# A change to a kernel

A Trainium2 kernel in raw Bass. Each change is traced through the code before it is run; then its result is given, and at the end why.

## The inputs

From the reference program:

~~~python
D_MODEL = 1024
BATCH = 1
SEQ = 1024
DEPTH = 2
DEC_BATCH = 8
DEC_SEQ = 8
PAST_LEN = 256
PAGE_SIZE = 128
N_HEADS_A = 8
HEAD_DIM = 64
WIDTH_A = N_HEADS_A * HEAD_DIM
N_GROUPS_B = 8
GROUP_DIM = 64
WIDTH_B = N_GROUPS_B * GROUP_DIM
CHUNK = 128
Q_BLOCK = 128
EPS = 1e-6
IN_COLS = 4 * WIDTH_A + N_HEADS_A + 3 * WIDTH_B + 2 * D_MODEL
kernel_name = "fox_gmlp_gated_hybrid_step"
_drawn_inputs = setup_inputs
def setup_inputs(seed: int = 0) -> dict:
    key = jax.random.key(seed)
    ks = jax.random.split(key, 20)
    n_pages = PAST_LEN // PAGE_SIZE
    n_used = DEC_BATCH * n_pages
    n_pool = n_used + n_used // 4
    f32 = jnp.float32
    nrm = lambda k, shape, s: jax.random.normal(k, shape, f32) * s
    page_table = jax.random.permutation(ks[0], n_pool)[:n_used].reshape(DEC_BATCH, n_pages).astype(jnp.int32)
    return {
        "x_prompt": nrm(ks[1], (BATCH, SEQ, D_MODEL), 1.0),
        "x_sample": nrm(ks[2], (DEC_BATCH, DEC_SEQ, D_MODEL), 1.0),
        "cache_k": nrm(ks[3], (DEPTH, n_pool, PAGE_SIZE, N_HEADS_A, HEAD_DIM), 1.0),
        "cache_v": nrm(ks[4], (DEPTH, n_pool, PAGE_SIZE, N_HEADS_A, HEAD_DIM), 1.0),
        "cache_logf": jax.nn.log_sigmoid(3.0 + nrm(ks[5], (DEPTH, n_pool, PAGE_SIZE, N_HEADS_A), 1.0)),
        "page_table": page_table,
        "norm_g": 1.0 + nrm(ks[6], (DEPTH, D_MODEL), 0.05),
        "w_in": nrm(ks[7], (DEPTH, D_MODEL, IN_COLS), D_MODEL ** -0.5),
        "b_forget": 3.0 + nrm(ks[8], (DEPTH, N_HEADS_A), 0.5),
        "q_norm_g": 1.0 + nrm(ks[9], (DEPTH, HEAD_DIM), 0.05),
        "k_norm_g": 1.0 + nrm(ks[10], (DEPTH, HEAD_DIM), 0.05),
        "v_norm_g": 1.0 + nrm(ks[11], (DEPTH, WIDTH_B), 0.05),
        "w_s": nrm(ks[12], (DEPTH, N_GROUPS_B, CHUNK, CHUNK), CHUNK ** -0.5),
        "b_s": 1.0 + nrm(ks[13], (DEPTH, N_GROUPS_B, CHUNK), 0.1),
        "w_proj_a": nrm(ks[14], (DEPTH, WIDTH_A, D_MODEL), WIDTH_A ** -0.5),
        "w_proj_b": nrm(ks[15], (DEPTH, WIDTH_B, D_MODEL), WIDTH_B ** -0.5),
        "w_out": nrm(ks[16], (DEPTH, D_MODEL, D_MODEL), D_MODEL ** -0.5),
    }
def setup_inputs(seed=0):
    import zlib
    import numpy as np
    out = dict(_drawn_inputs(seed))
    spreads = {}
    factors = {'cache_logf': 3.064, 'q_norm_g': 8.0}
    for name, (base, spread) in spreads.items():
        noise = np.random.default_rng([zlib.crc32(name.encode()), seed]).standard_normal(out[name].shape)
        drawn = base * np.exp(spread * noise) if base else spread * noise
        out[name] = __import__('jax').numpy.asarray(drawn.astype(out[name].dtype))
    for name, factor in factors.items():
        out[name] = (out[name] * factor).astype(out[name].dtype)
    return out
~~~

## The kernel

This version passes the check below. Parts that the changes do not touch are left out, as marked.

~~~python
import concourse.bass as bass
from concourse import mybir
from contextlib import ExitStack
F32 = mybir.dt.float32
F32R = mybir.dt.float32r
I32 = mybir.dt.int32
ALU = mybir.AluOpType
ACT = mybir.ActivationFunctionType
AX = mybir.AxisListType
P = 128
D = 1024
KT = D // P
SEQ, DEPTH, DB, DT, PAST = 1024, 2, 8, 8, 256
NS_TOK = DB * DT
NTOK = SEQ + NS_TOK
H, HD = 8, 64
WA = H * HD
PAIRS = H // 2
NT = SEQ // P + 1
# ... lines 20 to 22 left out
N_POOL, NPG = 20, PAST // P
EPS = 1e-6
C_Q, C_K, C_V, C_GA = 0, WA, 2 * WA, 3 * WA
C_F = 4 * WA
C_U = C_F + H
C_VB, C_GB = C_U + WA, C_U + 2 * WA
C_MA = C_U + 3 * WA
C_MB = C_MA + D
IN_COLS = C_MB + D
NEG = -float(2.0 ** 100)
GC = 0.044715
# ... lines 34 to 39 stand in the diff
    def __call__(self, name, shape, dt=F32):
        n = 4
        for s in shape[1:]:
            n *= s
        t = self.nc.alloc_sbuf_tensor_at(f"{self.tag}_{name}", shape, dt, offset=self.at)
        self.at += (n + 31) // 32 * 32
        return t
# ... lines 47 to 51 left out
        last = nc.tensor.matmul(out, sl, mh, start=False, stop=stop and i == n - 1)
# ... lines 53 to 55 left out
def shared_weights(nc, g):
    A = Region(nc, "aw", g.at_w)
    g.a_whi, g.a_wlo = A("whi", [P, KT, WID], F32R), A("wlo", [P, KT, WID], F32R)
# ... lines 59 to 61 left out
    B = Region(nc, "bw", g.b_at - 4 * 4096)
    g.b_whi, g.b_wlo = B("whi", [P, 4, 512], F32R), B("wlo", [P, 4, 512], F32R)
    M = Region(nc, "mw", g.me_at)
    g.m_whi, g.m_wlo = M("whi", [P, 6, 512], F32R), M("wlo", [P, 6, 512], F32R)
    g.o_w = Region(nc, "ow", g.b_at - 4 * 4096)("w", [P, 2 * KT, 2, 512], F32R)
# ... lines 67 to 69 left out
def first_tile(nc, g, t, out, ks):
    r = slice(t * P, (t + 1) * P)
    for k in ks:
        last = three(nc, out[:, 0:WID], [(g.h_hi[:, k, r], g.h_lo[:, k, r], g.a_whi[:, k, :], g.a_wlo[:, k, :])],
                     k == 0, k == KT - 1)
    return last
def all_through(eng, g):
    eng.wait_ge(g.pe_through, g.phases)
    eng.wait_ge(g.act_through, g.phases)
# ... lines 79 to 84 stand in the diff
                 src[:, 0:3 * WA].rearrange("p (s n) -> p s n", s=3)[:, :, p * P:(p + 1) * P]).then_inc(done, 16)
    sp.dma_start(out[:, 3 * P:WID], src[:, C_F:C_F + H]).then_inc(done, 16)
def x_rows(g, t):
    return row(g.xp2, t) if t < PT_ else g.xs2[:, :]
def rows_phase(nc, g, norm_g):
    R = Region(nc, "in", g.b_at)
    S = g.sem("i", 0)
    z_first = g.sem("a", 0)("z")
    NX, NR = 4, 4
# ... lines 94 to 100 left out
    assert R.at <= g.end, (R.tag, R.at, g.end)
# ... lines 102 to 105 left out
    made, gains_in, consts, w_hi, w_lo = S("made"), S("gains"), S("consts"), S("whi"), S("wlo")
# ... lines 107 to 157 left out
    def _(pool):
# ... lines 159 to 162 left out
        nc.gpsimd.affine_select(out=g.ident[:, :], in_=g.ident[:, :], compare_op=ALU.not_equal, fill=1.0,
                                base=0, pattern=[[-1, P]], channel_multiplier=1).then_inc(made, 1)
        nc.gpsimd.affine_select(out=mask[:, :], in_=mask[:, :], compare_op=ALU.is_ge, fill=NEG,
                                base=0, pattern=[[-1, P]], channel_multiplier=1).then_inc(made, 1)
# ... lines 167 to 232 left out
def output_phase(nc, l, g):
    R = Region(nc, "wo", g.free_rows + 2880)
    S = g.sem("w", l)
    FIRST, NX, NW, NST = 4, 4, 16, 4
# ... lines 237 to 242 left out
    R.at = g.b_at - 4 * 4096 + NW * 4096
    sqj = R("sqj", [P, D])
    ss, ms, rs, ex = R("ss", [P, 2]), R("ms", [P, 2]), R("rs", [P, 2]), R("ex", [P, 1])
    stage, stage_a = R("stage", [P, NST, 512]), R("stagea", [P, 4, WID])
    assert R.at <= g.end, (R.tag, R.at, g.end)
    a_whi, a_wlo = g.a_whi, g.a_wlo
# ... lines 249 to 254 left out
    aw_in, aw_hi, aw_lo = [S(f"aw{i}") for i in range(4)], S("awhi"), S("awlo")
    m_hi, m_lo, y_ps, y_ready = S("mhi"), S("mlo"), S("yps"), S("yready")
    ss_r, ms_r, rs_r, hn_r, tr_r, h_hi, h_lo, own = (S("ss"), S("ms"), S("rs"), S("hn"), S("tr"), S("hhi"),
                                                    S("hlo"), S("own"))
    normed = l + 1 < DEPTH
    z_first = g.sem("a", l + 1)("z") if normed else None
# ... lines 261 to 270 left out
    def _(sp):
        def load(t):
            if t >= NX:
                sp.wait_ge(y_out[t % NX], 16 * (t // NX))
                if normed:
# ... lines 276 to 278 left out
        for u in range(PRE_OUT, NW):
# ... lines 280 to 283 left out
                         .rearrange("a p n -> (a p) n")).then_inc(w_in[slot(u)], 16)
            if u == 7 and normed:
# ... lines 286 to 300 stand in the diff
    @block.scalar
    def _(act):
        def split_w(u):
            if u >= PRE_OUT:
                act.wait_ge(w_in[slot(u)], 16 * ((u - PRE_OUT) // NST + 1))
                nc.scalar.activation(whi[:, u, :], stage[:, slot(u), :], ACT.Copy).then_inc(w_hi, 1)
        def evac(t):
            act.wait_ge(tr_r, t + 1)
            for b in range(2):
                nc.scalar.activation(g.h_hi[:, 4 * b:4 * b + 4, t * P:t * P + ROWS[t]],
                                     hps[b][:, :].rearrange("p (k r) -> p k r", k=4)[:, :, 0:ROWS[t]],
                                     ACT.Copy).then_inc(h_hi, 1)
# ... lines 313 to 315 left out
        for t in range(FIRST, NT):
            r = slice(t * P, t * P + ROWS[t])
            nc.scalar.activation(g.h_hi[:, :, r], g.m[:, :, r], ACT.Copy, scale=0.5).then_inc(m_hi, 1)
        if not normed:
            return
        for t in range(NT):
            act.wait_ge(y_ready, t + 1)
            if t:
                act.wait_ge(ss_r, t)
                if t >= 2:
# ... lines 326 to 336 stand in the diff
    def _(pool):
        all_through(pool, g)
        g.sem.clear(pool)
        nc.gpsimd.memset(ex[:, :], -0.5).then_inc(own, 1)
        pool.wait_ge(own, 1)
        for u in range(PRE_OUT, NW, 2):
            pool.wait_ge(w_hi, u - PRE_OUT + 1)
            nc.gpsimd.tensor_tensor(wlo[:, u, :], stage[:, slot(u), :], whi[:, u, :].bitcast(F32),
                                    ALU.subtract).then_inc(w_lo_p, 1)
        if not normed:
            return
        for t in range(NT):
            pool.wait_ge(ms_r, t + 1)
            if t >= 2:
# ... lines 351 to 360 stand in the diff
        def split_w(u):
            if u >= PRE_OUT:
                dve.wait_ge(w_hi, u - PRE_OUT + 1)
                nc.vector.tensor_tensor(wlo[:, u, :], stage[:, slot(u), :], whi[:, u, :].bitcast(F32),
                                        ALU.subtract).then_inc(w_lo_v, 1)
        def evac(t):
            for b in range(2):
                r = slice(t * P, t * P + ROWS[t])
                dve.wait_ge(h_hi, 2 * t + b + 1)
                nc.vector.tensor_tensor(g.h_lo[:, 4 * b:4 * b + 4, r],
                                        hps[b][:, :].rearrange("p (k r) -> p k r", k=4)[:, :, 0:ROWS[t]],
                                        g.h_hi[:, 4 * b:4 * b + 4, r].bitcast(F32),
                                        ALU.subtract).then_inc(h_lo, 1)
# ... lines 374 to 376 left out
        for t in range(FIRST, NT):
            r = slice(t * P, t * P + ROWS[t])
            dve.wait_ge(m_hi, t - FIRST + 1)
            nc.vector.scalar_tensor_tensor(g.h_lo[:, :, r], g.m[:, :, r], 0.5, g.h_hi[:, :, r].bitcast(F32),
                                           ALU.mult, ALU.subtract).then_inc(m_lo, 1)
# ... lines 382 to 409 left out
    def _(pe):
# ... lines 411 to 419 left out
        def unit(t, half, k, out):
            r = slice(t * P, t * P + ROWS[t])
            u = half * KT + k
            return three(nc, out[0:ROWS[t], :], [(g.h_hi[:, k, r], g.h_lo[:, k, r], whi[:, u, :], wlo[:, u, :])],
                         k == 0, k == KT - 1)
        g.sem.cleared(pe)
        for k in range(KT):
            if k < PRE_OUT:
                pe.wait_ge(*g.out_units[k])
            wait_split(pe, k)
            pe.wait_ge(g.head_lo, k + 1)
            for t in range(FIRST):
                unit(t, 0, k, yps0[t])
        for t in range(NT):
            if t >= FIRST:
                pe.wait_ge(m_lo, t - FIRST + 1)
                pe.wait_ge(y_ready, t - FIRST + 1)
# ... lines 437 to 447 left out
        if normed:
            pe.wait_ge(aw_lo, KT)
# ... lines 450 to 457 left out
NHEAD = 3
FB = 2 * KT
NF = 4
class Filler:
# ... lines 462 to 464 left out
        self.at = 0
        self.split = 0
        self.open = False
# ... lines 468 to 473 left out
    def read(self, left):
        while len(self.unread) > left:
            f = self.unread.pop(0)
            self.plan.append(("E", f))
            self.unsaved.append(f)
# ... lines 479 to 481 left out
    def half(self):
        if self.at == len(self.pieces):
            return
        b, c, half = self.pieces[self.at]
        if half == 0:
            self.read(1)
        self.plan.append(("P", b, c, half))
        self.at += 1
        self.open = half == 0
        if half:
            self.spill(0)
            self.unread.append(3 * b + c)
            if c == 2:
                self.weights(2 * b + 2 + NF)
    def chunk(self):
        self.half()
        self.half()
    def before_z(self):
        if self.open:
            self.half()
        self.read(0)
    def end(self):
        while self.at < len(self.pieces):
            self.half()
        self.read(0)
        self.spill(0)
def attention_plan():
    plan = []
    fill = Filler(plan)
    for t in range(NT):
# ... lines 512 to 514 left out
        if t >= 3:
            fill.weights(min(t - 2, NF))
    plan += [("F",)]
# ... lines 518 to 529 stand in the diff
    plan += [("S", 0, 2)]
    fill.half()
    fill.read(0)
    plan += [("S", 0, 3)]
    fill.half()
    fill.half()
    after = {}
# ... lines 537 to 546 left out
        at = [3, 5, 7, 9, 11, 13, 15, 17, 19]
# ... lines 548 to 582 left out
def attention_phase(nc, l, g):
    plan = attention_plan()
    R = Region(nc, "at", g.free_attention)
    S = g.sem("a", l)
    NW, NST, NTH = KT, 4, 3
# ... lines 588 to 590 left out
    R.at = g.at_w + 2 * KT * WID * 4
# ... lines 592 to 596 left out
    qk, k_lo = R("qk", [P, NHEAD, 2, SEQ], F32R), R("klo", [P, NHEAD, SEQ], F32R)
# ... lines 598 to 613 left out
    ones = prob[0:H, SEQ:2 * SEQ]
    order, chunk_at, nchunk = {}, {}, 0
    count = {}
    for s in plan:
        order[s] = count.get(s[0], 0)
        count[s[0]] = order[s] + 1
# ... lines 620 to 668 left out
        first, last = sorted(((2 * p) % NHEAD, (2 * p + 1) % NHEAD))
# ... lines 670 to 755 left out
        last = count["Z"]
# ... lines 757 to 873 left out
    def _(pool):
        own = [0]
        def link(ins):
            own[0] += 1
            ins.then_inc(pool_own, 1)
            pool.wait_ge(pool_own, own[0])
# ... lines 880 to 922 left out
    normed = set()
# ... lines 924 to 934 left out
    def _(dve):
        own = [0]
        def link(ins):
            own[0] += 1
            ins.then_inc(dve_own, 1)
            dve.wait_ge(dve_own, own[0])
# ... lines 941 to 1167 left out
def spatial_phase(nc, l, g):
    R = Region(nc, "sg", g.b_at)
    S = g.sem("s", l)
    NST = 3
    stage = R("stage", [P, NST, 512])
    assert R.at == g.b_at + 6144
# ... lines 1174 to 1176 left out
    vh, vl = R("vh", [P, 2, WA], F32R), R("vl", [P, 2, WA], F32R)
    ws = R("ws", [P, H, P])
    w_hi_s, w_lo_s = R("wshi", [P, H, P], F32R), R("wslo", [P, H, P], F32R)
    g2, gvb = R("g2", [P, WA]), R("gvb", [P, WA])
    sqv, thv = R("sqv", [P, WA]), R("thv", [P, WA])
    vs = R("vs", [64, WA])
    bs = R("bs", [P, PAIRS, P])
    wb, wbT = R("wb", [64, H, 64]), R("wbT", [64, H, 64])
    ss, ms, rs, ex = (R(x, [P, 1]) for x in ("ss", "ms", "rs", "ex"))
    assert R.at <= g.end - 4480, (R.at, g.end)
# ... lines 1187 to 1192 stand in the diff
    pt_in, l_in = S("pt"), S("lp")
    cst, cst2, ws_in, wb_z, ws_m, ws_ps, ws_hi, ws_lo, wb_ps, wb_r = (S(x) for x in (
# ... lines 1195 to 1201 stand in the diff
        all_through(sp, g)
        sp.dma_start(ws[:, :, :], g.w_s[bass.ds(l, 1), :, :, :].rearrange("a g t s -> t (a g) s")).then_inc(ws_in, 16)
        sp.dma_start(gvb[:, :], g.v_norm_g[bass.ds(l, 1), :].to_broadcast([P, WA])).then_inc(cst, 16)
        for p in range(PAIRS):
            for hh in range(2):
                sp.dma_start(bs[HD * hh:HD * hh + HD, p, :],
                             g.b_s[bass.ds(l, 1), 2 * p + hh, :].to_broadcast([HD, P])).then_inc(cst, 16)
        sp.dma_start(g.pages[:, :], g.page_table[:, :]).then_inc(pt_in, 16)
        sp.wait_ge(wb_z, 1)
        for b in range(DB):
            sp.dma_start(wb[DT * b:DT * b + DT, :, DT * b:DT * b + DT],
                         g.w_s[bass.ds(l, 1), :, 0:DT, 0:DT].rearrange("a g t s -> t (a g) s")).then_inc(cst2, 16)
        for u in range(PRE_BRANCH):
            if u >= NST:
                sp.wait_ge(w_lo, u - NST + 1)
# ... lines 1217 to 1219 left out
        for b in range(DB):
            for i in range(NPG):
                at = sp.value_load(g.pages[0:1, NPG * b + i:NPG * b + i + 1], min_val=0, max_val=N_POOL - 1)
                sp.dma_start(g.lp[:, i, b * H:(b + 1) * H],
                             g.cache_logf[bass.ds(l, 1), bass.ds(at, 1), :, :]
                             .rearrange("a c p n -> (a c p) n")).then_inc(l_in, 16)
        for t in range(NT):
# ... lines 1227 to 1229 left out
            sp.wait_ge(g_r, t + 1)
# ... lines 1231 to 1233 left out
        sp.wait_ge(l_in, 16 * DB * NPG)
        sp.sem_inc(g.sp_through, 1)
    @block.scalar
    def _(act):
# ... lines 1238 to 1240 left out
        for t in range(NT):
            n = ROWS[t]
            if t == 1:
                for i in range(2):
                    act.wait_ge(ws_ps, i + 1)
                    nc.scalar.activation(w_hi_s[:, 4 * i:4 * i + 4, :],
                                         wps[i][:, :].rearrange("p (g t) -> p g t", g=4), ACT.Copy).then_inc(ws_hi, 1)
                act.wait_ge(wb_ps, 1)
                nc.scalar.activation(wbT[:, :, :], gps[0][0:64, :].rearrange("p (g t) -> p g t", g=H),
                                     ACT.Copy).then_inc(wb_r, 1)
            z = zps[t % 2][0:n, :]
            act.wait_ge(z_ready, t + 1)
            if t:
                act.wait_ge(w3_r, t)
                act.wait_ge(g2_r, t)
# ... lines 1256 to 1259 left out
            act.wait_ge(g2_r, t + 1)
# ... lines 1261 to 1264 left out
            if t < PT_:
# ... lines 1266 to 1268 left out
                nc.scalar.activation(vh[:, t % 2, :], g2[:, :], ACT.Copy).then_inc(vh_r, 1)
            if 2 <= t < 2 + PRE_BRANCH:
                u = t - 2
                act.wait_ge(w_in[u % NST], 16 * (u // NST + 1))
                nc.scalar.activation(b_whi[:, u, :], stage[:, u % NST, :], ACT.Copy).then_inc(w_hi, 1)
        act.drain().then_inc(g.act_through, 1)
    @block.gpsimd
    def _(pool):
        n_ = [0]
        linked = S("pown")
        def link(ins):
# ... lines 1280 to 1285 stand in the diff
        link(nc.gpsimd.memset(ex[:, :], -0.5))
        pool.wait_ge(ws_in, 16)
        link(nc.gpsimd.affine_select(out=ws[:, :, :], in_=ws[:, :, :], compare_op=ALU.is_ge, fill=0.0, base=0,
                                     pattern=[[0, H], [-1, P]], channel_multiplier=1))
        pool.wait_ge(cst2, 16 * DB)
        link(nc.gpsimd.affine_select(out=wb[:, :, :], in_=wb[:, :, :], compare_op=ALU.is_ge, fill=0.0, base=0,
                                     pattern=[[0, H], [-1, 64]], channel_multiplier=1))
        pool.sem_inc(ws_m, 1)
        for t in range(NT):
# ... lines 1295 to 1298 left out
            if 2 <= t < 2 + PRE_BRANCH:
                u = t - 2
# ... lines 1301 to 1306 stand in the diff
        def gating(t):
            dve.wait_ge(g_ps, t + 1)
# ... lines 1309 to 1315 left out
            else:
                for p in range(PAIRS):
                    for hh in range(2):
                        r = slice(HD * hh, HD * hh + HD)
                        last = nc.vector.tensor_tensor(
                            sT[r, p, SEQ:NTOK].rearrange("p (b t) -> p b t", t=DT),
                            gps[2 * (t % 2)][r, P * p + 64 * hh:P * p + 64 * hh + 64].rearrange("p (b t) -> p b t", t=DT),
                            bs[r, p, 0:DT].unsqueeze(1).to_broadcast([HD, DB, DT]), ALU.add)
            last.then_inc(g_r, 1)
        all_through(dve, g)
        dve.wait_ge(ws_m, 2)
        for t in range(NT):
            n = ROWS[t]
            if t == 1:
                for i in range(2):
                    dve.wait_ge(ws_hi, i + 1)
                    nc.vector.tensor_tensor(w_lo_s[:, 4 * i:4 * i + 4, :], wps[i][:, :].rearrange("p (g t) -> p g t", g=4),
                                            w_hi_s[:, 4 * i:4 * i + 4, :].bitcast(F32), ALU.subtract).then_inc(ws_lo, 1)
# ... lines 1334 to 1339 left out
            nc.vector.scalar_tensor_tensor(g2[0:n, :], thv[0:n, :], 1.0, z, ALU.add, ALU.mult).then_inc(g2_r, 1)
# ... lines 1341 to 1354 left out
    def _(pe):
# ... lines 1356 to 1383 left out
        def first_piece(c):
            at, n = CHUNKS[c]
            for k in range(KT):
                kk = slice(k % 4 * P, k % 4 * P + P)
                if c == 0 and k % 4 == 0:
                    pe.wait_ge(w_lo, k // 4 + 1)
# ... lines 1390 to 1395 left out
        g.sem.cleared(pe)
        for t in range(NT):
            n = ROWS[t]
            r = slice(t * P, t * P + n)
            if t >= 2:
                pe.wait_ge(g2_r, t - 1)
# ... lines 1402 to 1416 left out
        pe.wait_ge(g2_r, NT - 1)
        first_piece(1)
        gating(NT - 1)
# ... lines 1420 to 1426 stand in the diff
    plan = []
    halves = [(i, half) for i in range(len(pieces)) for half in range(2)]
    def half():
        i, part = halves.pop(0)
        if i == 3 and part == 0:
            plan.append(("M",))
        plan.append(("P", i, part))
        if part:
            plan.append(("E", i))
            if i and pieces[i - 1][0] != "U":
                plan.append(("H", i - 1))
        if i % 3 == 2 and 2 * (i // 3 + 2) + part < 2 * len(pieces) // 3:
            plan.append(("W", 2 * (i // 3 + 2) + part))
        if i in (30, 33):
            plan.append(("W", 2 * (i // 3 + 2) + part))
# ... lines 1442 to 1469 left out
def branches_phase(nc, l, g):
    R = Region(nc, "br", g.free_gate)
    S = g.sem("g", l)
    pieces, plan = branches_plan()
    NW, NST = 4, 3
# ... lines 1475 to 1480 left out
    prob, probT = R("prob", [64, PAST + 64]), R("probT", [P, NPG, 64])
    own_p = Region(nc, "br", g.a_at + (2 * PAIRS - 1) * NTOK * 4)("own", [64, DB, 64])
# ... lines 1483 to 1496 stand in the diff
    NU = 2 * len(pieces) // 3
    nth = {p: sum(q[0] == p[0] for q in pieces[:i]) for i, p in enumerate(pieces)}
    cbn = [sum(q[0] != "U" for q in pieces[:i]) for i in range(len(pieces))]
    w_in = [S(f"win{i}") for i in range(NST)]
# ... lines 1501 to 1513 stand in the diff
        if u >= PRE_BRANCH:
            eng.wait_ge(w_lo_v if u % 2 else w_lo_p, (u - PRE_BRANCH) // 2 + 1)
# ... lines 1516 to 1523 left out
        at, n = CHUNKS[c]
# ... lines 1525 to 1528 left out
    def _(sp):
# ... lines 1530 to 1551 left out
        def load_k(b):
            if b == NK - 1:
                sp.wait_ge(d_ps, 1)
            elif b >= NK:
                sp.wait_ge(k_ps, b - NK + 1)
            for i in range(NPG):
                sp.dma_start(kpg[:, b % NK, i, :],
                             g.cache_k[bass.ds(l, 1), bass.ds(page(b, i), 1), :, :]
                             .rearrange("a c p n -> (a c p) n")).then_inc(k_in[b % NK], 16)
        def load_v(b):
            if b >= NV:
                sp.wait_ge(v_ps, b - NV + 1)
            for i in range(NPG):
                sp.dma_start(vpg[:, b % NV, i, :],
                             g.cache_v[bass.ds(l, 1), bass.ds(page(b, i), 1), :, :]
                             .rearrange("a c p n -> (a c p) n")).then_inc(v_in[b % NV], 16)
# ... lines 1568 to 1588 left out
                elif x == "A" and m + 2 < 3 * PAIRS:
                    load_a(m + 2)
# ... lines 1591 to 1630 stand in the diff
                if u % 2 == 0:
                    pool.wait_ge(w_hi, u - PRE_BRANCH + 1)
                    nc.gpsimd.tensor_tensor(lo_of(u), stage[:, slot(u), :], hi_of(u).bitcast(F32),
                                            ALU.subtract).then_inc(w_lo_p, 1)
            elif s[0] == "H":
                hi, lo, src = hi_lo(s[1])
                pool.wait_ge(c_hi, cbn[s[1]] + 1)
                nc.gpsimd.tensor_tensor(lo, src, hi.bitcast(F32), ALU.subtract).then_inc(c_lo, 1)
        pool.drain().then_inc(g.pool_through, 1)
    @block.scalar
    def _(act):
        for s in plan:
            if s[0] == "M":
                all_through(act, g)
            elif s[0] == "W":
# ... lines 1646 to 1648 left out
                if u >= NU:
                    act.wait_ge(k_ps, DB)
                    act.wait_ge(q_ps, DB)
                    act.wait_ge(v_ps, DB)
                elif half:
                    act.wait_ge(z_ready, 3 * blk + 3)
                else:
# ... lines 1656 to 1662 stand in the diff
                        dst = qbd[r, p, :, :].rearrange("p b (q h) -> p b q h", h=H)[:, :, :, 2 * p + hh]
                        src = g.qk_s[r, 0, p, :].rearrange("p (b q) -> p b q", q=DT)
                        nc.scalar.activation(dst, src, ACT.Copy).then_inc(qbd_r, 1)
# ... lines 1666 to 1683 left out
            elif s[0] == "H":
                hi, lo, src = hi_lo(s[1])
                act.wait_ge(e_out, s[1] + 1)
                nc.scalar.activation(hi, src, ACT.Copy).then_inc(c_hi, 1)
            elif s[0] == "K":
# ... lines 1689 to 1693 left out
                nc.scalar.activation(kT[:, b % 2, :, P:2 * P], kps[1][:, :].rearrange("p (c r) -> p c r", c=4),
                                     ACT.Copy).then_inc(kT_r, 1)
# ... lines 1696 to 1705 left out
    def _(dve):
        n_own = [0]
        def link(ins):
            n_own[0] += 1
            ins.then_inc(own_v, 1)
            dve.wait_ge(own_v, n_own[0])
# ... lines 1712 to 1721 stand in the diff
                    dve.wait_ge(w_hi, u - PRE_BRANCH + 1)
                    nc.vector.tensor_tensor(lo_of(u), stage[:, slot(u), :], hi_of(u).bitcast(F32),
                                            ALU.subtract).then_inc(w_lo_v, 1)
            elif s[0] == "D":
                dve.wait_ge(d_ps, 1)
                nc.vector.tensor_copy(later[:, :], dps[0:64, 0:PAST])
                nc.vector.tensor_copy(newc[:, :], dps[0:H, PAST:PAST + 64]).then_inc(d_done, 1)
            elif s[0] == "E":
# ... lines 1730 to 1737 left out
                nc.vector.scalar_tensor_tensor(th[:, 0:n], th[:, 0:n], 1.0, z, ALU.add, ALU.mult).then_inc(g2_r, 1)
                dve.wait_ge(g2_r, i + 1)
                if x == "U":
# ... lines 1741 to 1747 left out
                    dve.sem_inc(s_used, 1)
# ... lines 1749 to 1774 left out
            elif s[0] == "R":
# ... lines 1776 to 1780 left out
                nc.vector.tensor_copy(own_p[:, b, :], pps[0:64, 2 * 64:3 * 64]).then_inc(pT_r, 1)
            elif s[0] == "O":
                dve.wait_ge(v_ps, DB + 1)
# ... lines 1784 to 1790 left out
    def _(pe):
        g.sem.cleared(pe)
# ... lines 1793 to 1804 stand in the diff
                i, half = s[1:]
                if i < 3:
# ... lines 1807 to 1810 left out
                if half == 0 and i >= 3:
                    pe.wait_ge(g2_r, i - 2)
                if i == 3:
                    pe.wait_ge(unit_lo, u + 1)
# ... lines 1815 to 1826 left out
            elif s[0] == "K":
                b = s[1]
                pe.wait_ge(k_in[b % NK], 16 * NPG * (b // NK + 1))
                if b:
                    pe.wait_ge(kT_r, b)
                else:
                    pe.wait_ge(first_free, NT)
# ... lines 1834 to 1875 left out
            elif s[0] == "O":
                pe.wait_ge(pT_r, DB)
# ... lines 1878 to 1883 left out
def merge_phase(nc, l, g):
    R = Region(nc, "me", g.free_rows)
    S = g.sem("m", l)
    NW, NST, NG = 6, 3, 4
# ... lines 1888 to 1894 left out
    NU = KT * PER
# ... lines 1896 to 1899 left out
    FIRST, LAST = PRE_MERGE, NU + PRE_OUT
    def slot(u):
        return (u - FIRST) % NST
# ... lines 1903 to 1906 left out
    def wait_split(eng, u):
        if u >= FIRST:
            eng.wait_ge(w_lo_v if u % 2 else w_lo_p, (u - FIRST) // 2 + 1)
    p_ready, m_a, m_b, m_r, k_hi, k_lo = S("p"), S("ma"), S("mb"), S("mr"), S("khi"), S("klo")
    head = slice(0, 512)
    c_lo, o_r, piece_free, merge_units = g.c_lo, g.o_r, g.piece_free, g.merge_units
    g.head_lo = k_lo
    g.out_units = [(w_lo_v if u % 2 else w_lo_p, (NU + u - FIRST) // 2 + 1) for u in range(PRE_OUT)]
    def banks(i):
        return (4, 6, 0, 2)[i % 4]
    block = g.block
    @block.sync
    def _(sp):
        def gates(j):
            if j >= KT:
                return
            if j >= NG:
                sp.wait_ge(m_b, 3 * (j - NG + 1))
# ... lines 1925 to 1929 left out
        for u in range(FIRST, LAST):
# ... lines 1931 to 1941 left out
        sp.sem_inc(g.sp_through, 1)
    @block.scalar
    def _(act):
        all_through(act, g)
        for u in range(FIRST, LAST):
            act.wait_ge(w_in[slot(u)], 16 * ((u - FIRST) // NST + 1))
# ... lines 1948 to 1950 left out
            nc.scalar.activation(hi_of(u), stage[:, slot(u), :], ACT.Copy).then_inc(w_hi, 1)
        for k in range(KT):
            act.wait_ge(m_b, max(3 * k + 2, 3 * (NG + k // 2) + 3))
# ... lines 1954 to 1965 left out
    def _(dve):
# ... lines 1967 to 1971 left out
        def head_lo(k):
# ... lines 1973 to 1978 left out
        for i, (j, c) in enumerate(steps):
# ... lines 1980 to 1992 left out
            nc.vector.tensor_tensor(m, m, tb, ALU.add).then_inc(m_b, 1)
# ... lines 1994 to 2001 left out
    def _(pe):
        g.sem.cleared(pe)
        for i, (j, c) in enumerate(steps):
            at, n = CHUNKS[c]
            b = banks(i)
            if i >= 4:
                pe.wait_ge(m_b, i - 3)
# ... lines 2009 to 2014 left out
            for x, (hi, lo) in enumerate(((g.a_hi, g.a_lo), (g.b_hi, g.b_lo))):
                u = PER * j + x
                if u < FIRST and c == 0:
# ... lines 2018 to 2027 left out
class State:
    pass
# ... lines 2030 to 2036 stand in the diff
        if key not in self.of:
            self.of[key], self.open[key] = {}, ExitStack()
        def named(name):
            if name not in self.of[key]:
                self.of[key][name] = self.open[key].enter_context(self.nc.semaphore(f"{letter}{l}_{name}"))
            return self.of[key][name]
        return named
    def numbers(self, key):
        nums = sorted(s.num for s in self.of[key].values())
        firsts = [n for n in nums if n - 1 not in nums]
        return [range(a, next(b for b in range(a, 999) if b not in nums)) for a in firsts]
    def clear(self, pool):
        if len(self.order) >= 3:
            for r in self.numbers(self.order[-3]):
                pool.sem_clear(r)
# ... lines 2052 to 2060 stand in the diff
        return [r for key in self.order[-2:] for r in self.numbers(key)]
def program(nc, x_prompt, x_sample, cache_k, cache_v, cache_logf, page_table, norm_g, w_in, b_forget, q_norm_g,
            k_norm_g, v_norm_g, w_s, b_s, w_proj_a, w_proj_b, w_out,
# ... lines 2064 to 2082 left out
    g.gains = nc.dram_tensor("gains", (DEPTH + 1, D), F32, kind="Internal").ap()
# ... lines 2084 to 2088 left out
    with ctx:
        g.pe_through, g.act_through, g.dve_through, g.pool_through, g.sp_through, done = (
            ctx.enter_context(nc.semaphore(f"{x}_through")) for x in ("pe", "act", "dve", "pool", "sp", "cleared"))
        g.sem = Semaphores(nc, done)
        g.phases = 0
        def phase(letter, l, build, *args):
            g.sem.order.append((letter, l))
            build(*args)
            g.sem.release()
# ... lines 2098 to 2100 left out
        K = Region(nc, "keep", (nc.sbuf_base + 31) // 32 * 32)
# ... lines 2102 to 2104 left out
        g.pages = K("pages", [1, DB * NPG], I32)
        g.free = K.at
        A = Region(nc, "keepa", K.at)
        g.logf = A("logf", [P, NT, H])
        g.qk_s = A("qks", [P, 2, PAIRS, NS_TOK])
        g.v_s = A("vs", [NS_TOK, WA])
        g.free_attention = A.at
        g.a_s = A("as", [P, PAIRS, NS_TOK])
        g.lp = A("lp", [P, NPG, DB * H])
        g.free_gate = A.at
        ab = 2 * PAIRS * NTOK * 4
        E = Region(nc, "end", g.end - ab)
        g.a_hi, g.a_lo = E("ahi", [P, PAIRS, NTOK], F32R), E("alo", [P, PAIRS, NTOK], F32R)
        g.a_at, g.b_at = g.end - ab, g.end - 2 * ab
        B = Region(nc, "endb", g.b_at)
        g.b_hi, g.b_lo = B("bhi", [P, PAIRS, NTOK], F32R), B("blo", [P, PAIRS, NTOK], F32R)
# ... lines 2121 to 2128 stand in the diff
            end = g.end
            for l in range(DEPTH):
# ... lines 2131 to 2137 left out
        with nc.Block() as block:
            @block.gpsimd
            def _(pool):
                for r in g.sem.left():
                    pool.sem_clear(r)
                for own in (g.pe_through, g.act_through, g.dve_through, g.pool_through, g.sp_through, done):
# ... lines 2144 to 2163 left out
~~~

## The check

Each version is built for the chip and then run in the instruction-level simulator with its race detector on. The run must end, and the outputs must be finite and agree with the reference within bounds. A version can fail by a data race, a semaphore race, a deadlock, NaN or inf, wrong values, a read of memory that it has not written, or a refusal by the build. The simulator fills memory that was never written with NaN and refuses most reads of bytes that still belong to an earlier tile. The race detector takes semaphore waits and drains, with what follows from them, as order. Queue order serves between TensorE's matmuls and transposes, except in the row-tile case below; on another engine it does not order a compute instruction's write after an earlier compute instruction's read, whatever the distance. It also counts as data races, when nothing orders them, two engines on one PSUM bank and 32-partition quadrant, reads included; two matmuls from different row tiles of one tiling mode into one bank and quadrant; and two Pool instructions in which different Q7 cores both read or both write the same 16 partitions, the cores being counted from each operand's start partition. A wait on an engine's compute instruction covers its earlier compute instructions. Most reads of SBUF or PSUM bytes last written under another tensor's name are refused, padding included.

## Change 1, to the kernel above

~~~diff
--- before.py
+++ after.py
@@ -34,6 +34,7 @@
 GS = 0.7978845608028654
 WID = 3 * P + H
 PRE_BRANCH, PRE_MERGE, PRE_OUT = 4, 4, 4
+NK, NV = 3, 2
 class Region:
     def __init__(self, nc, tag, start):
         self.nc, self.tag, self.at = nc, tag, start
@@ -79,6 +80,13 @@
     eng.wait_ge(g.dve_through, g.phases)
     eng.wait_ge(g.pool_through, g.phases)
     eng.wait_ge(g.sp_through, g.phases)
+def decode_tensors(nc, g):
+    R = Region(nc, "dec", g.at_w + (KT - 2) * 4096)
+    g.selb, g.selh, g.smask = R("selb", [64, DB, 64]), R("selh", [H, 64]), R("smask", [64, DB, 64])
+    assert R.at <= g.me_at, (R.at, g.me_at)
+    g.kpg = Region(nc, "br", g.me_at)("k", [P, NK, NPG, WA])
+    last = g.kpg[:, NK - 1, 0, :]
+    g.above, g.ones, g.nub = last[:, 0:P], last[:, P:2 * P], last[0:64, 2 * P:2 * P + 64]
 def load_pair(sp, g, l, p, k, out, done):
     src = g.w_in[bass.ds(l, 1), k * P:(k + 1) * P, :].rearrange("a p n -> (a p) n")
     sp.dma_start(out[:, 0:3 * P].rearrange("p (s n) -> p s n", s=3),
@@ -286,15 +294,17 @@
                 sp.dma_start(gain[:, :], g.gains[bass.ds(l + 1, 1), :].to_broadcast([P, D])).then_inc(consts, 16)
             if u >= 8 and u % 2:
                 load((u - 8) // 2)
+        for k in range(4):
+            if normed:
+                load_pair(sp, g, l + 1, 0, k, stage_a[:, k, :], aw_in[k])
         for t in range(NT):
             sp.wait_ge(y_ready, t + 1)
             sp.dma_start(y_rows(t), xt[0:ROWS[t], t % NX, :]).then_inc(y_out[t % NX], 16)
             if t + NX < NT:
                 load(t + NX)
-            if normed and t < KT:
-                if t >= 4:
-                    sp.wait_ge(aw_lo, t - 3)
-                load_pair(sp, g, l + 1, 0, t, stage_a[:, t % 4, :], aw_in[t % 4])
+            if normed and t + 4 < KT:
+                sp.wait_ge(aw_lo, t + 1)
+                load_pair(sp, g, l + 1, 0, t + 4, stage_a[:, t % 4, :], aw_in[t % 4])
         for i in range(NX):
             sp.wait_ge(y_out[i], 16 * ((NT - i + NX - 1) // NX))
         sp.sem_inc(g.sp_through, 1)
@@ -326,11 +336,12 @@
                     act.wait_ge(ms_r, t - 1)
             nc.scalar.activation(sqj[0:ROWS[t], :], xt[0:ROWS[t], t % NX, :], ACT.Square,
                                  accum_out=ss[0:ROWS[t], t % 2:t % 2 + 1]).then_inc(ss_r, 1)
+            if t < KT:
+                act.wait_ge(m_lo, NT - FIRST)
+                act.wait_ge(aw_in[t % 4], 32 * (t // 4 + 1))
+                nc.scalar.activation(a_whi[:, t, :], stage_a[:, t % 4, :], ACT.Copy).then_inc(aw_hi, 1)
             if t:
                 evac(t - 1)
-                act.wait_ge(m_lo, NT - FIRST)
-                act.wait_ge(aw_in[(t - 1) % 4], 32 * ((t - 1) // 4 + 1))
-                nc.scalar.activation(a_whi[:, t - 1, :], stage_a[:, (t - 1) % 4, :], ACT.Copy).then_inc(aw_hi, 1)
         evac(NT - 1)
         act.drain().then_inc(g.act_through, 1)
     @block.gpsimd
@@ -351,10 +362,10 @@
                 pool.wait_ge(hn_r, t - 1)
             nc.gpsimd.tensor_tensor(rs[0:ROWS[t], t % 2:t % 2 + 1], ms[0:ROWS[t], t % 2:t % 2 + 1],
                                     ex[0:ROWS[t], :], ALU.pow).then_inc(rs_r, 1)
-            if t:
-                pool.wait_ge(aw_hi, t)
-                nc.gpsimd.tensor_tensor(a_wlo[:, t - 1, :], stage_a[:, (t - 1) % 4, :],
-                                        a_whi[:, t - 1, :].bitcast(F32), ALU.subtract).then_inc(aw_lo, 1)
+            if t < KT:
+                pool.wait_ge(aw_hi, t + 1)
+                nc.gpsimd.tensor_tensor(a_wlo[:, t, :], stage_a[:, t % 4, :],
+                                        a_whi[:, t, :].bitcast(F32), ALU.subtract).then_inc(aw_lo, 1)
         pool.drain().then_inc(g.pool_through, 1)
     @block.vector
     def _(dve):
@@ -518,12 +529,16 @@
     fill.half()
     plan += [("X", 0, NT - 2)]
     fill.half()
+    fill.half()
+    fill.read(0)
     plan += [("W", 1, k) for k in range(2)]
-    fill.chunk()
+    fill.half()
     plan += [("X", 0, NT - 1), ("C",), ("N", 0)]
     for i in range(1, 4):
+        fill.half()
+        fill.read(0)
         plan += [("W", 1, k) for k in (2 * i, 2 * i + 1)]
-        fill.chunk()
+        fill.half()
     fill.read(0)
     plan += [("S", 0, 0), ("S", 0, 1)]
     fill.half()
@@ -1187,6 +1202,7 @@
     zps, wps, gps = g.value_banks, g.bank[2:4], g.bank[4:8]
     g.unit_banks = [wps[0], zps[1], zps[0]]
     value_taken, value_units = g.value_taken, g.value_units
+    constants_done = g.sem("g", l)("zq")
     u_ready, u_used = g.sem("g", l)("z"), g.sem("g", l)("wu")
     w_in = [S(f"win{i}") for i in range(NST)]
     w_hi, w_lo = S("whi"), S("wlo")
@@ -1195,7 +1211,7 @@
         "cst", "cst2", "ws", "wbz", "wsm", "wsps", "wshi", "wslo", "wbps", "wbr"))
     z_ready, sq_r, w3_r, th_r, g2_r, ss_r, ms_r, rs_r, vb_r, vh_r, vl_r, g_ps, g_r, out = (S(x) for x in (
         "z", "sq", "w3", "th", "g2", "ss", "ms", "rs", "vb", "vh", "vl", "gps", "gr", "out"))
-    g.unit_lo, g.gate_free, g.first_free = w_lo, g2_r, g_r
+    g.unit_lo, g.first_free, g.pages_in = w_lo, g_r, (l_in, 16 * DB * NPG)
     block = g.block
     @block.sync
     def _(sp):
@@ -1280,6 +1296,38 @@
             n_[0] += 1
             ins.then_inc(linked, 1)
             pool.wait_ge(linked, n_[0])
+        above, ones, nub, selb, selh, smask = g.above, g.ones, g.nub, g.selb, g.selh, g.smask
+        sm4 = smask[:, :, :].rearrange("p b (c t) -> p b c t", t=DT)
+        def constants(part):
+            if part == 0:
+                link(nc.gpsimd.memset(ones, 1.0))
+                link(nc.gpsimd.affine_select(out=above, in_=ones, compare_op=ALU.is_gt, fill=0.0, base=0,
+                                             pattern=[[-1, P]], channel_multiplier=1))
+            elif part == 1:
+                link(nc.gpsimd.memset(nub, -1.0))
+                link(nc.gpsimd.affine_select(out=nub, in_=nub, compare_op=ALU.is_ge, fill=0.0, base=0,
+                                             pattern=[[1, 64]], channel_multiplier=-1))
+                link(nc.gpsimd.affine_select(out=nub.rearrange("p (b t) -> p b t", t=DT),
+                                             in_=nub.rearrange("p (b t) -> p b t", t=DT),
+                                             compare_op=ALU.is_ge, fill=0.0, base=0,
+                                             pattern=[[-DT, DB], [0, DT]], channel_multiplier=1))
+            elif part == 2:
+                link(nc.gpsimd.affine_select(out=selh[:, :].rearrange("p (q h) -> p q h", h=H),
+                                             in_=ones[0:H, 0:64].rearrange("p (q h) -> p q h", h=H),
+                                             compare_op=ALU.is_equal, fill=0.0, base=0,
+                                             pattern=[[0, DT], [-1, H]], channel_multiplier=1))
+                link(nc.gpsimd.memset(selb[:, :, :], 1.0))
+                link(nc.gpsimd.affine_select(out=selb[:, :, :].rearrange("p b (q h) -> p b q h", h=H),
+                                             in_=selb[:, :, :].rearrange("p b (q h) -> p b q h", h=H),
+                                             compare_op=ALU.is_equal, fill=0.0, base=0,
+                                             pattern=[[-H, DB], [0, DT], [-1, H]], channel_multiplier=1))
+            elif part == 3:
+                link(nc.gpsimd.memset(smask[:, :, :], 0.0))
+                link(nc.gpsimd.affine_select(out=sm4, in_=sm4, compare_op=ALU.is_equal, fill=NEG, base=0,
+                                             pattern=[[-1, DB], [1, DB], [0, DT]], channel_multiplier=0))
+                link(nc.gpsimd.affine_select(out=sm4, in_=sm4, compare_op=ALU.is_ge, fill=NEG, base=0,
+                                             pattern=[[0, DB], [0, DB], [-H, DT]], channel_multiplier=1))
+                pool.sem_inc(constants_done, 1)
         all_through(pool, g)
         g.sem.clear(pool)
         nc.gpsimd.memset(wb[:, :, :], 0.0).then_inc(wb_z, 1)
@@ -1301,6 +1349,8 @@
                 pool.wait_ge(w_hi, u + 1)
                 nc.gpsimd.tensor_tensor(b_wlo[:, u, :], stage[:, u % NST, :], b_whi[:, u, :].bitcast(F32),
                                         ALU.subtract).then_inc(w_lo, 1)
+            if 3 <= t < 7:
+                constants(t - 3)
         pool.drain().then_inc(g.pool_through, 1)
     @block.vector
     def _(dve):
@@ -1420,7 +1470,6 @@
         pe.wait_ge(g2_r, NT)
         first_piece(2)
         pe.drain().then_inc(g.pe_through, 1)
-NK, NV = 3, 2
 def branches_plan():
     pieces = [(x, j, c) for j in range(PAIRS) for x in "UB" for c in range(3)]
     pieces += [("A", j, c) for j in range(PAIRS) for c in range(3)]
@@ -1483,14 +1532,14 @@
     qbd = R("qbd", [P, PAIRS, DB, 64])
     later = R("later", [64, PAST])
     newc = R("newc", [H, 64])
-    selb, selh, smask = R("selb", [64, DB, 64]), R("selh", [H, 64]), R("smask", [64, DB, 64])
+    selb, selh, smask = g.selb, g.selh, g.smask
     nmx, sm, rc = R("nmx", [64, 1]), R("sm", [64, 1]), R("rc", [64, 1])
-    assert R.at <= g.me_at, (R.at, g.me_at)
-    R.at = g.me_at
-    kpg, vpg = R("k", [P, NK, NPG, WA]), R("v", [P, NV, NPG, WA])
+    assert R.at <= g.at_w + (KT - 2) * 4096, R.at
+    R.at = g.me_at + NK * NPG * WA * 4
+    kpg, vpg = g.kpg, R("v", [P, NV, NPG, WA])
     kT = R("kT", [P, 2, PAIRS, PAST])
     assert R.at <= g.b_at - 4 * 4096, (R.at, g.b_at)
-    above, ones, nub = (kpg[:, NK - 1, 0, 0:P], kpg[:, NK - 1, 0, P:2 * P], kpg[0:64, NK - 1, 0, 2 * P:2 * P + 64])
+    above, ones, nub = g.above, g.ones, g.nub
     zps, kps, qps, pps, vps = g.unit_banks, g.bank[3:5], g.bank[5], g.bank[6], g.bank[7]
     dps = qps
     columns = {"U": C_U, "B": C_GB, "A": C_GA}
@@ -1501,13 +1550,13 @@
     w_hi, w_lo_p, w_lo_v, w_used = S("whi"), S("wlop"), S("wlov"), S("wu")
     s_in, a_in = [S("sin0"), S("sin1")], [S("ain0"), S("ain1")]
     k_in, v_in = [S(f"k{i}") for i in range(NK)], [S(f"v{i}") for i in range(NV)]
-    cst, zq, qbd_r, d_ps, d_done = S("cst"), S("zq"), S("qbd"), S("dps"), S("dd")
+    zq, qbd_r, d_ps, d_done = S("zq"), S("qbd"), S("dps"), S("dd")
     z_ready, sq_r, w3_r, th_r, g2_r, e_out, s_used, c_hi, c_lo = (S(x) for x in (
         "z", "sq", "w3", "th", "g2", "eo", "su", "chi", "clo"))
     k_ps, kT_r, q_ps, b_r, e_r, p_r, r_ps, pT_r, v_ps, o_r = (S(x) for x in (
         "kps", "kT", "qps", "b", "e", "p", "rps", "pT", "vps", "o"))
     own_v, fills = S("own"), S("fills")
-    unit_lo, first_free = g.unit_lo, g.first_free
+    unit_lo, first_free, pages_in = g.unit_lo, g.first_free, g.pages_in
     g.merge_units = [(w_lo_v if u % 2 else w_lo_p, (NU + u - PRE_BRANCH) // 2 + 1) for u in range(PRE_MERGE)]
     g.c_lo, g.o_r, g.piece_free = c_lo, o_r, (g2_r, len(pieces))
     def wait_split(eng, u):
@@ -1591,40 +1640,8 @@
         sp.sem_inc(g.sp_through, 1)
     @block.gpsimd
     def _(pool):
-        n = [0]
-        def link(ins):
-            n[0] += 1
-            ins.then_inc(cst, 1)
-            pool.wait_ge(cst, n[0])
-        def constants():
-            link(nc.gpsimd.memset(ones, 1.0))
-            link(nc.gpsimd.affine_select(out=above, in_=ones, compare_op=ALU.is_gt, fill=0.0, base=0,
-                                         pattern=[[-1, P]], channel_multiplier=1))
-            link(nc.gpsimd.memset(nub, -1.0))
-            link(nc.gpsimd.affine_select(out=nub, in_=nub, compare_op=ALU.is_ge, fill=0.0, base=0,
-                                         pattern=[[1, 64]], channel_multiplier=-1))
-            link(nc.gpsimd.affine_select(out=nub.rearrange("p (b t) -> p b t", t=DT),
-                                         in_=nub.rearrange("p (b t) -> p b t", t=DT),
-                                         compare_op=ALU.is_ge, fill=0.0, base=0,
-                                         pattern=[[-DT, DB], [0, DT]], channel_multiplier=1))
-            link(nc.gpsimd.affine_select(out=selh[:, :].rearrange("p (q h) -> p q h", h=H),
-                                         in_=ones[0:H, 0:64].rearrange("p (q h) -> p q h", h=H),
-                                         compare_op=ALU.is_equal, fill=0.0, base=0,
-                                         pattern=[[0, DT], [-1, H]], channel_multiplier=1))
-            pool.wait_ge(fills, 2)
-            link(nc.gpsimd.affine_select(out=selb[:, :, :].rearrange("p b (q h) -> p b q h", h=H),
-                                         in_=selb[:, :, :].rearrange("p b (q h) -> p b q h", h=H),
-                                         compare_op=ALU.is_equal, fill=0.0, base=0,
-                                         pattern=[[-H, DB], [0, DT], [-1, H]], channel_multiplier=1))
-            sm4 = smask[:, :, :].rearrange("p b (c t) -> p b c t", t=DT)
-            link(nc.gpsimd.affine_select(out=sm4, in_=sm4, compare_op=ALU.is_equal, fill=NEG, base=0,
-                                         pattern=[[-1, DB], [1, DB], [0, DT]], channel_multiplier=0))
-            link(nc.gpsimd.affine_select(out=sm4, in_=sm4, compare_op=ALU.is_ge, fill=NEG, base=0,
-                                         pattern=[[0, DB], [0, DB], [-H, DT]], channel_multiplier=1))
-            pool.sem_inc(zq, 1)
         all_through(pool, g)
         g.sem.clear(pool)
-        constants()
         for s in plan:
             if s[0] == "W":
                 u = s[1]
@@ -1656,7 +1673,7 @@
                     act.wait_ge(w_used, blk + 1)
                 nc.scalar.activation(hi_of(u), stage[:, slot(u), :], ACT.Copy).then_inc(w_hi, 1)
             elif s[0] == "D":
-                act.wait_ge(fills, 3)
+                act.wait_ge(fills, 2)
                 for p in range(PAIRS):
                     for hh in range(2):
                         r = slice(HD * hh, HD * hh + HD)
@@ -1712,10 +1729,8 @@
         for s in plan:
             if s[0] == "M":
                 all_through(dve, g)
-                nc.vector.memset(selb[:, :, :], 1.0).then_inc(fills, 1)
-                nc.vector.memset(smask[:, :, :], 0.0).then_inc(fills, 1)
+                nc.vector.memset(own_p[:, :, :], 0.0).then_inc(fills, 1)
                 nc.vector.memset(qbd[:, :, :, :], 0.0).then_inc(fills, 1)
-                nc.vector.memset(own_p[:, :, :], 0.0).then_inc(fills, 1)
             elif s[0] == "W":
                 u = s[1]
                 if u % 2:
@@ -1793,12 +1808,13 @@
         for s in plan:
             if s[0] == "D":
                 pe.wait_ge(zq, 1)
+                pe.wait_ge(*pages_in)
                 nc.tensor.matmul(dps[0:64, 0:P], g.lp[:, 0, :], above, start=True, stop=False)
                 nc.tensor.matmul(dps[0:64, 0:P], g.lp[:, 1, :], ones, start=False, stop=True)
                 nc.tensor.matmul(dps[0:64, P:2 * P], g.lp[:, 1, :], above, start=True, stop=True)
                 nc.tensor.matmul(dps[0:H, PAST:PAST + 64], g.logf[0:NS_TOK, PT_, :], nub,
                                  start=True, stop=True).then_inc(d_ps, 1)
-                pe.wait_ge(fills, 4)
+                pe.wait_ge(fills, 1)
                 nc.tensor.matmul(vps[:, :], g.v_s[:, 0:P], own_p[:, :, :].rearrange("p b n -> p (b n)"),
                                  start=True, stop=False)
             elif s[0] == "P":
@@ -2030,7 +2046,7 @@
 class Semaphores:
     def __init__(self, nc, done):
         self.nc, self.done = nc, done
-        self.of, self.open, self.count = {}, {}, 0
+        self.of, self.open, self.count, self.ahead = {}, {}, 0, 0
         self.order = []
     def __call__(self, letter, l):
         key = (letter, l)
@@ -2052,9 +2068,10 @@
             self.count += 1
             pool.sem_inc(self.done, 1)
     def cleared(self, pe):
-        if self.count:
-            pe.wait_ge(self.done, self.count)
+        if self.ahead:
+            pe.wait_ge(self.done, self.ahead)
     def release(self):
+        self.ahead = self.count
         if len(self.order) >= 3:
             self.open[self.order[-3]].close()
     def left(self):
@@ -2121,8 +2138,9 @@
         g.m = Region(nc, "m", K.at)("m", [P, KT, NTOK])
         g.free_rows = K.at + KT * NTOK * 4
         g.at_w = g.free_attention + 4 * 2048
-        g.me_at = K.at + 41344
+        g.me_at = K.at + 41504
         shared_weights(nc, g)
+        decode_tensors(nc, g)
         g.bank = [ctx.enter_context(nc.psum_tensor(f"bank{i}", [P, 512], F32)) for i in range(8)]
         with nc.Block() as g.block:
             phase("i", 0, rows_phase, nc, g, norm_g)
~~~

### Trace

1. Hunks, in the diff's order.
 - `NK, NV` move up, with no change of value.
 - `decode_tensors` allocates `selb`, `selh`, `smask` at `at_w + (KT-2)*4096` and `kpg` at `me_at`, with three views in slot 2.
 - Output SP: the first four `load_pair` calls come before the row loop, the rest in it.
 - Output ACT and Pool: the next layer's weight split shifts from `t-1` to `t`, guarded by `t < KT`.
 - The attention plan moves `W` entries relative to filler halves.
 - Spatial: `constants_done` is created, `pages_in` is exported, `gate_free` goes, and `constants(part)` runs at t=3..6.
 - Branches: region sums change, `cst` and the old `constants()` go, `fills` falls from 4 to 2, and PE gains a wait on `pages_in`.
 - `Semaphores.cleared` waits for `ahead`, not `count`.
 - `me_at` grows by 160 bytes.

2. Space. Past K.at: logf is 288, qks 2048 and vs 2048, so free_attention = 4384 and at_w = 12576. The decode start is 12576+24576 = 37152. selb 2048, selh 256 and smask 2048 end at 41504, which equals `me_at`, so the assert holds exactly. free_gate is 4384+1024+512 = 5920. The old branches region ended at or below 41344, its own assert's bound. Taking 4352 out gives at most 36992, under 37152. kpg 12288, vpg 8192 and kT 8192 start at me_at as before, 160 bytes higher. The total against `b_at - 16384` cannot be formed from the printed lines, and the growth is small.

3. Output weights for l=0. `stage_a` has four slots. SP preloads k=0..3, each load giving two increments of 16, and ACT waits `aw_in[t%4] >= 32*(t//4+1)`. At t=0 that is 32. At t=4 it is 64, and SP issues load 4 into slot 0 in its t=0 trip after `aw_lo >= 1`. Does this close a cycle? `aw_lo` 1 needs Pool t=0, which needs `ms_r` 1 and `aw_hi` 1. ACT gives `aw_hi` 1 right after Square 0, behind `m_lo >= 5`. DVE's loop for `m_lo` stands before its row work, so nothing there waits on y. At t=7 slot 3 holds load 7, issued in trip 3 after `aw_lo` 4. Trip 8 does neither ACT nor Pool weight work. `aw_lo` ends at KT=8, which PE's final wait asks for. No cycle shows.

4. Slot reuse there: load t+4 waits `aw_lo >= t+1`. Pool's subtraction t reads the slot after ACT's copy t, by `aw_hi`, so both readers are covered.

5. Attention plan. A half with half=0 first does `read(1)`. The second opening half is followed by `read(0)`, which drains `unread` before the `W` entries, and `half()` then continues. Each site still has two halves, as `chunk` had. The three extra opening halves replace no others, except that one `fill.half()` is added before the first `W` while `chunk` became one half, so the count is equal. What W and E wait on is left out, and nothing printed makes a backward wait.

6. Constants in spatial. Pool passes `all_through` before them, so attention's tenants of these bytes are finished. Parts 0..3 run at t=3..6. Every instruction goes through `link`, whose counter and semaphore `pown` stay in step across the phase. All outputs start at partition 0, so the Q7 cores match between neighbours. `ones` is written in part 0 before `above` and `selh` read it. `selb` and `smask` get their memset under the same name before the select. No operand is in PSUM. Do spatial's value weights reach past at_w+24576? Their allocation is left out, so this stays open; the boundary `KT-2` units of 4096 fits such a layout.

7. `zq`. `g.sem("g", l)("zq")` and the later `S("zq")` return one object by `named`. One `sem_inc` follows the last link. The key is open until its own turn to be cleared, two phases after branches. `l_in` belongs to `s`, is cleared by Pool in merge after `all_through`, and PE's new wait is finished by then.

8. Matmul "D". The old `zq` came after Pool's `all_through` in branches, so it also covered DVE's reads of banks 5 and 7 in `gating`. Now it fires at spatial t=6. What orders bank 5? "D" likely follows "M", since DVE copies into `later` in it. `half()` places M directly before ("P",3,0), where PE waits `g2_r >= 1`. That increment comes from DVE's E 0, behind gating 8 in its program, and a wait covers earlier instructions. If D follows P 3, the bank is ordered. The plan's placement of D is left out. `lp` is covered by `pages_in`; `logf` and `v_s` by Pool's spatial `all_through`.

9. `fills`. DVE now fills `own_p` (1) and then `qbd` (2). PE waits 1 before reading `own_p`; ACT waits 2 before writing `qbd`. Both match. `selb` and `smask` no longer need DVE. SP's load of slot 2 of `kpg` still waits for `d_ps`, which follows the last read of `above`, `ones` and `nub`.

10. `cleared`. Numbers freed at the release of phase n-1 were cleared in n-1, and `ahead` holds the count through that clear. Reuse in phase n is thus safe. The old wait also carried this phase's `all_through`, so PE loses a barrier. Merge has `c_lo`, `o_r` and `piece_free`; branches has `first_free`, `unit_lo` and `g2_r`; spatial has `value_taken` and `value_units`. These stand in for it.

11. Output is barer: PE waits `out_units[k]` and `head_lo >= k+1`, then writes `yps0[t]`. Merge uses pairs 4, 6, 0, 2, and PE's last trip (i=23) waits only `m_b >= 20`. ACT may make k=0's high part at `m_b >= 15`. If DVE's `head_lo(0)` falls inside its loop, its reads of steps 20..23 could meet PE's new writes, and the Trainium skill's PSUM page says two engines on one bank and quadrant collide. Where DVE calls `head_lo`, and whether PE waits for `m_b` at merge's tail, is left out. This is a possibility that the printed lines do not establish.

12. Weighing. The counts, spaces and names that are printed all agree, and step 3 shows no cycle. The riskiest new access is PE's early bank write in output; the printed wait is `pe.wait_ge(g.head_lo, k + 1)`, which closes it only together with an unseen line. Next is bank 5 in D, closed by `g2_r`. The forecast is a pass, with a data race from the weakened `cleared` as the main alternative.

Verdict before the run: it passes the check (chance of passing: 62 in 100).

### Result

The version failed with a data race.

~~~text
PsumBankConflict: PSUM bank conflict (core 0): PE WRITE(bank4) and the earlier DVE READ(bank4) both use PSUM bank 4, partitions 0-31, and nothing orders them: the earlier instruction is DVE instruction #1103 and engine PE is only synchronized with DVE instructions through #1101.
Prior Instruction I-11800 : DVE TensorScalarPtr wait:S[m0_p]>=41 out=[dt.float32@m_m_64_set+7296:[[8704, 128], [1, 320]]] in=[dt.float32@mg_gate_11475_set+5120:[[8704, 128], [1, 320]], 1, dt.float32@bank4_set:[[512, 128], [1, 320]]] op0=AluOpType.add reverse0=False op1=AluOpType.mult reverse1=False apply_transpose=False is_tensor_scalar_addr=False is_scalar_tensor_tensor=True is_tensor_tensor_scan=False negate_second_output=False  update:S[m0_ma]++1
Current Instruction I-12908 :  PE Matmult wait:S[m0_klo]>=1 out=[dt.float32@bank4_set:[[512, 128], [1, 512]]] in=[dt.float32r@ow_w_74_set:[[16384, 128], [1, 512]], dt.float32r@keep_hhi_49_set:[[8704, 128], [1, 128]]] start_tensor_calc=True stop_tensor_calc=False tile_size=(128, 128) tile_position=(0, 0) 
~~~

## Trying a fix

Step 11 found this. `m0_p >= 41` marks trip 20 of the merge, on bank 4. PE's last merge wait, `m_b >= 20`, covers trips 0 to 19 only, and `klo >= 1` adds nothing. The weakened `cleared` exposed it; PE must wait for all `3 * KT` trips.

~~~diff
--- before.py
+++ after.py
@@ -435,4 +435,5 @@
                          k == 0, k == KT - 1)
         g.sem.cleared(pe)
+        pe.wait_ge(*g.merge_read)
         for k in range(KT):
             if k < PRE_OUT:
@@ -1928,4 +1929,5 @@
     c_lo, o_r, piece_free, merge_units = g.c_lo, g.o_r, g.piece_free, g.merge_units
     g.head_lo = k_lo
+    g.merge_read = (m_b, 3 * KT)
     g.out_units = [(w_lo_v if u % 2 else w_lo_p, (NU + u - FIRST) // 2 + 1) for u in range(PRE_OUT)]
     def banks(i):
~~~

`m_b` rises once on each of the 24 merge trips, after DVE's reads, so 24 covers every bank. DVE needs nothing from output PE to reach it, hence no deadlock, and the merge semaphores are still live. The `ahead` change stays. The remaining risk is a later race in attention of layer 1, whose PE lines are left out and which the first fault may have hidden. Chance of passing: 80 in 100.

The patched version passed the check.

The run bears out the missing order: the patch cures the reported pair and keeps `ahead`, though no chip ran it. The message puts output's first write in bank 4, which DVE last reads in trip 20, so 21 counts of `m_b` would order that pair, and the try's "all `3 * KT` trips" asks more than this write needs. The banks of the other `yps0` tiles are not printed, and 24 covers them whichever they are. It gives up the overlap of output's first matmuls with DVE's last merge trips. Raising ACT's `m_b` wait for k=0 to 24 would be no substitute. The write had waited for `klo >= 1` and was still not ordered after trip 20, so DVE makes `head_lo(0)` before that trip. It would then wait there for a high part that ACT gives only after trip 23, which is a deadlock. The pass shows no further race in layer 1's attention.

## Why change 1 failed

The rule is that a TensorE write to a PSUM bank and quadrant that another engine has read must be ordered after the last of those reads, by a wait on the reader or by a chain of waits through other engines. The passing kernel had one in `cleared`: `self.count` included the output phase's own clear, which Pool makes after `all_through(pool, g)` and so after merge's DVE. `self.ahead`, saved at `release`, leaves that clear out.

The Trainium skill's PSUM page has a TensorE write and a VectorE read of one bank and quadrant at once raise `PSUM_COLLISION`. An earlier write would destroy the unread sum. A chip is exposed, depending on timing (not run).

The trace in hindsight. Step 10 went wrong. It saw that "PE loses a barrier" but listed stand-ins only for merge, branches and spatial, and named none for output. Step 11 then found the place, yet called it unestablished. Step 12 said that `head_lo` closes the access only together with an unseen line, and still forecast a pass.

The printed code gave more. The last four merge steps use pairs 4, 6, 0 and 2, taken as two banks each, hence all eight banks, and PE's printed merge waits cover none of those steps. So whichever banks `yps0` holds, the only printed wait on DVE's merge work in the output phase before its first write is `head_lo` at 1. The expression `max(3 * k + 2, 3 * (NG + k // 2) + 3)` shows the high parts for k below 6 being made while the loop may still run; only those for k = 6 and 7 wait for 24. Asking what old `cleared` ordered for output's first write pointed to a race.

Step 5's remark that the extra halves "replace no others" contradicts its own equal count: three halves stand before and after at the first site.

To carry over. When a wait on a clear or phase counter is weakened, list for each phase the first accesses behind it, in PSUM and in SBUF. For each, find the remaining wait, direct or through another engine, that covers the earlier conflicting accesses to the same bytes or, in PSUM, to the same bank and quadrant. Where that wait is a count, compare it with the count that the last such access reaches.
